# A change to a kernel

A Trainium2 kernel in Tile. Each change is traced through the code before it is run; then its result is given, and at the end why.

## The inputs

From the reference program:

~~~python
D_MODEL = 1024
BATCH = 1
SEQ = 512
DEPTH = 2
GRID_W = 64
CTX_LEN = 256
N_MIXERS = 4
HEAD_DIM = 64
GQA_HEADS = 16
GQA_KV_HEADS = 4
CONV_WIDTH = 31
DIFF_HEADS = 8
DIFF_V_DIM = 2 * HEAD_DIM
SWA_HEADS = 16
SWA_KV_HEADS = 4
WINDOW = 128
Q_BLOCK = 128
D_FF = 4 * D_MODEL
ROPE_THETA = 10000.0
EPS = 1e-6
NEG_INF = -1e30
kernel_name = 'hybrid_interleaved_dit_prefix_trunk'
_drawn_inputs = setup_inputs
def setup_inputs(seed: int = 0) -> dict:
    key = jax.random.key(seed)
    ks = iter(jax.random.split(key, 48))
    D = D_MODEL
    def nrm(shape, scale):
        return jax.random.normal(next(ks), shape, jnp.float32) * scale
    def gain(shape):
        return 1.0 + nrm(shape, 0.02)
    nA, nB, nC, nD = (_n_layers_of(m) for m in range(N_MIXERS))
    gqa_w = (GQA_HEADS + 2 * GQA_KV_HEADS) * HEAD_DIM
    swa_w = (SWA_HEADS + 2 * SWA_KV_HEADS) * HEAD_DIM
    return {
        'x': nrm((BATCH, SEQ, D), 1.0),
        'c': nrm((BATCH, D), 1.0),
        'ctx': nrm((BATCH, CTX_LEN, D), 1.0),
        'c_ctx': nrm((D,), 1.0),
        'norm1_g': gain((DEPTH, D)),
        'norm2_g': gain((DEPTH, D)),
        'mod_w': nrm((DEPTH, D, 6 * D), 0.5 * D ** -0.5),
        'mod_b': nrm((DEPTH, 6 * D), 0.02),
        'mlp_up': nrm((DEPTH, D, D_FF), D ** -0.5),
        'mlp_down': nrm((DEPTH, D_FF, D), D_FF ** -0.5),
        'gqa_w_qkv': nrm((nA, D, gqa_w), D ** -0.5),
        'gqa_q_g': gain((nA, HEAD_DIM)),
        'gqa_k_g': gain((nA, HEAD_DIM)),
        'gqa_w_o': nrm((nA, GQA_HEADS * HEAD_DIM, D), (GQA_HEADS * HEAD_DIM) ** -0.5),
        'conv_w_pw1': nrm((nB, D, 2 * D), D ** -0.5),
        'conv_b_pw1': nrm((nB, 2 * D), 0.02),
        'conv_w_dw': nrm((nB, CONV_WIDTH, D), CONV_WIDTH ** -0.5),
        'conv_b_dw': nrm((nB, D), 0.02),
        'conv_ln_g': gain((nB, D)),
        'conv_ln_b': nrm((nB, D), 0.02),
        'conv_w_pw2': nrm((nB, D, D), D ** -0.5),
        'conv_b_pw2': nrm((nB, D), 0.02),
        'diff_w_qkv': nrm((nC, D, 3 * DIFF_HEADS * DIFF_V_DIM), D ** -0.5),
        'diff_q_g': gain((nC, HEAD_DIM)),
        'diff_k_g': gain((nC, HEAD_DIM)),
        'diff_lam_q1': nrm((nC, HEAD_DIM), 0.1),
        'diff_lam_k1': nrm((nC, HEAD_DIM), 0.1),
        'diff_lam_q2': nrm((nC, HEAD_DIM), 0.1),
        'diff_lam_k2': nrm((nC, HEAD_DIM), 0.1),
        'diff_subln_g': gain((nC, DIFF_V_DIM)),
        'diff_w_o': nrm((nC, DIFF_HEADS * DIFF_V_DIM, D), (DIFF_HEADS * DIFF_V_DIM) ** -0.5),
        'swa_w_qkv': nrm((nD, D, swa_w), D ** -0.5),
        'swa_q_g': gain((nD, HEAD_DIM)),
        'swa_k_g': gain((nD, HEAD_DIM)),
        'swa_sink': nrm((nD, SWA_HEADS), 0.5),
        'swa_w_o': nrm((nD, SWA_HEADS * HEAD_DIM, D), (SWA_HEADS * HEAD_DIM) ** -0.5),
    }
def setup_inputs(seed=0):
    import zlib
    import numpy as np
    out = dict(_drawn_inputs(seed))
    spreads = {}
    factors = {'ctx': 5.129,
     'norm1_g': 8.0,
     'norm2_g': 4.345,
     'gqa_q_g': 8.0,
     'gqa_k_g': 8.0,
     'conv_b_pw1': 64.0,
     'conv_b_dw': 64.0,
     'conv_ln_g': 64.0,
     'conv_ln_b': 64.0,
     'conv_b_pw2': 64.0}
    for name, (base, spread) in spreads.items():
        noise = np.random.default_rng([zlib.crc32(name.encode()), seed]).standard_normal(out[name].shape)
        drawn = base * np.exp(spread * noise) if base else spread * noise
        out[name] = jnp.asarray(drawn.astype(out[name].dtype))
    for name, factor in factors.items():
        out[name] = (out[name] * factor).astype(out[name].dtype)
    return out
~~~

## The kernel

This version passes the check below. Parts that the changes do not touch are left out, as marked.

~~~python
from contextlib import ExitStack
import numpy as np
import concourse.bass as bass
import concourse.tile as tile
from concourse import mybir
from concourse._compat import with_exitstack
F32 = mybir.dt.float32
F32R = mybir.dt.float32r
AF = mybir.ActivationFunctionType
ALU = mybir.AluOpType
AX = mybir.AxisListType
PSUM = bass.MemoryType.PSUM
P = 128
D = 1024
NT = D // P
SEQ = 512
CTX = 256
DFF = 4096
HD = 64
NH = 16
NKV = 4
NKEY = CTX + SEQ
NKT = NKEY // P
TAPS = 31
PAD = TAPS // 2
EPS = 1e-6
NPH = 4
NGRP = D * NPH // P
NBLK = 7
SHUF = 2
OFFJ = 6
LASTD = 3
KVCUT = [2, 3, 4]
NU = 16
SPLIT = (3,)
POOLW = (11, 12, 13, 43, 44, 56)
WOT = ((4, 4, 0), (0, 0, 0))
FULL = [t for t in range(NKT) if t not in SPLIT]
B0 = 1
SHORT = (0, 1, 2, 4)
def taps_of(blocks):
    return [(NPH * sh + d + PAD, d, sh) for sh in range(-4, 5) for d in range(1 - NPH, NPH)
# ... lines 43 to 49 stand in the diff
    POFF[_n] = (_o, _w)
# ... lines 51 to 57 stand in the diff
    COFF[_n] = (_o, _w)
    _o += _w
NCST = _o
@with_exitstack
def trunk(ctx: ExitStack, tc: tile.TileContext, par, cst, xT, cT, modp, modt, wqkv, wo, up, down, pw1, wtoe, pw2, out):
    nc = tc.nc
    pers = ctx.enter_context(tc.tile_pool(name="pers", bufs=1))
    wraw = ctx.enter_context(tc.tile_pool(name="wraw", bufs=2))
    whl = ctx.enter_context(tc.tile_pool(name="whl", bufs=4))
    sm = ctx.enter_context(tc.tile_pool(name="sm", bufs=4))
    tp = ctx.enter_context(tc.tile_pool(name="tp", bufs=1))
    def tmp(n=512, dt=F32):
        return tp.tile([P, n], dt, tag="t", name="t", bufs=6)
    ps = ctx.enter_context(tc.tile_pool(name="ps", bufs=1, space=PSUM))
    rr = [0]
    def mm_bank():
        i = rr[0] % 5
        rr[0] += 1
        if i < 3:
            return ps.tile([P, 512], F32, tag="mm", name="mm", bufs=3)
        return ps.tile([P, 512], F32, tag="pv", name="pv", bufs=2)
    def sn_bank():
        return ps.tile([P, 512], F32, tag="sn", name="sn", bufs=3)
    def ms_bank():
        return ps.tile([P, 512], F32, tag="sn", name="sn", bufs=3)
    par_t = pers.tile([P, NPAR], F32, name="par_t")
    nc.sync.dma_start(par_t, par)
    def pcol(name, i=0, n=1):
        o, _ = POFF[name]
# ... lines 87 to 93 stand in the diff
    nc.vector.memset(inv_d, 1.0 / D)
    ones_r = pers.tile([P, P], F32R, name="ones_r")
    nc.scalar.copy(ones_r, ones)
    def act_set(name):
        tc.keep_in_program_order(nc.scalar.preload_act_table_set(name))
    act_set("natural_log_exp_and_others")
    sil = pers.tile([P, NT, 2], F32, name="sil")
    sil4 = pers.tile([P, NT * 4 + 96], F32R, name="sil4")
    nc.vector.memset(sil4[:, NT * 4:].bitcast(F32), 0.0)
    s4 = sil4[:, 0:NT * 4].rearrange("p (k q) -> p k q", q=4)
    cc = pcol("cc", 0, 16).rearrange("p (k q) -> p k q", q=2)
    nc.scalar.activation(sil, cc, AF.Exp, scale=-1.0)
    nc.vector.tensor_scalar(out=sil, in0=sil, scalar1=1.0, scalar2=None, op0=ALU.add)
    nc.vector.reciprocal(out=sil, in_=sil)
    nc.vector.tensor_tensor(out=sil, in0=sil, in1=cc, op=ALU.mult)
    nc.scalar.copy(s4[:, :, 0:2], sil)
    nc.vector.tensor_tensor(out=s4[:, :, 2:4], in0=sil, in1=s4[:, :, 0:2].bitcast(F32), op=ALU.subtract)
    hh, hl = [], []
    spare = [pers.tile([P, SEQ], F32, tag=f"{n}{j}", name="m2") for j in range(4, NT) for n in ("hh", "hl")]
    extra = [None, 0]
    def split_parts(raw, pos):
        res = []
        pool = whl
        if extra[0] is not None and pos < extra[1] and pos // 2 % 2 == 0:
            pool = extra[0]
        def part(i, eng=nc.gpsimd if pos in POOLW else nc.vector):
            hi = pool.tile([P, 1024], F32R, tag="whi", name="whi", bufs=4)
            lo = pool.tile([P, 1024], F32R, tag="wlo", name="wlo", bufs=4)
            r = raw[:, i * 1024:(i + 1) * 1024]
            nc.scalar.copy(hi, r)
            eng.tensor_tensor(out=lo, in0=r, in1=hi.bitcast(F32), op=ALU.subtract)
            res.append((hi, lo))
        def at(o, n):
            hi, lo = res[o // 1024]
            o %= 1024
            return hi[:, o:o + n], lo[:, o:o + n]
        return lambda *e: part(0, *e), lambda *e: part(1, *e), at
    def split(raw, pos):
        first, second, at = split_parts(raw, pos)
        first()
        second()
        return at
    wlist = []
# ... lines 137 to 161 left out
    wpos = [0]
    def w_load():
        raw = wraw.tile([P, 2048], F32, tag="raw", name="raw")
        nc.sync.dma_start(raw, wlist[wpos[0]])
        wpos[0] += 1
        return raw, wpos[0] - 1
# ... lines 168 to 177 left out
    def rsqrt_small(v, n):
        s = sm.tile([P, 8], F32, tag="s1", name="s1")
        nc.scalar.activation(s[:, :n], v, AF.Ln)
        r0 = sm.tile([P, 8], F32, tag="s2", name="s2")
        nc.scalar.activation(r0[:, :n], s[:, :n], AF.Exp, scale=-0.5)
        t = sm.tile([P, 8], F32, tag="s3", name="s3")
        nc.vector.tensor_tensor(out=t[:, :n], in0=r0[:, :n], in1=r0[:, :n], op=ALU.mult)
        nc.vector.scalar_tensor_tensor(out=t[:, :n], in0=t[:, :n], scalar=-0.5, in1=v, op0=ALU.mult, op1=ALU.mult)
        r = sm.tile([P, 8], F32, tag="s4", name="s4")
        nc.vector.scalar_tensor_tensor(out=r[:, :n], in0=t[:, :n], scalar=1.5, in1=r0[:, :n], op0=ALU.add, op1=ALU.mult)
        return r
# ... lines 189 to 195 left out
        v = sm.tile([P, 8], F32, tag="s0", name="s0")
# ... lines 197 to 203 left out
        nc.tensor.matmul(rb, lhsT=ones, rhs=dg[:, :nt * P], start=True, stop=True)
    class SqAcc:
# ... lines 206 to 208 left out
        def add(self, src, hf):
# ... lines 210 to 216 left out
    def norm_half(sq, hf, A, B):
        if hf == 0:
            norm_half.sn = [sn_bank(), sn_bank()]
        rb = norm_half.sn[hf][:, 0:256]
# ... lines 221 to 223 left out
    def pair_gemm(evac, after, ticks=(0, 0, 0)):
# ... lines 225 to 246 left out
        nc.tensor.matmul(acc, lhsT=ahi, rhs=bhi, start=first, stop=False)
        nc.tensor.matmul(acc, lhsT=ahi, rhs=blo, start=False, stop=False)
        nc.tensor.matmul(acc, lhsT=alo, rhs=bhi, start=False, stop=last)
# ... lines 250 to 259 left out
            raw = wraw.tile([P, 1024], F32, tag="mraw", name="mraw", bufs=2)
# ... lines 261 to 294 left out
        for _ in range(k):
# ... lines 296 to 315 left out
        at[key] = (ah, al)
    def mlp(l, after):
        final = after is None
        sq = SqAcc(nc.vector)
        with tc.tile_pool(name=f"mlp{l}", bufs=1) as mp:
            at = {}
            extra[0], extra[1] = mp, mlp_end[l]
            for kind, g in mlp_order():
# ... lines 324 to 338 left out
                elif g < 7 or final:
                    for i in range(2):
                        w = w_next()
                        for m in range(4):
# ... lines 343 to 345 left out
                            parts = [slice(0, SEQ)]
                            if g == 7 and j == NT - 1:
                                parts = HS
                            for hs in parts:
                                acc = mm_bank()
# ... lines 351 to 357 left out
                else:
                    ws = [w_next(1), w_next(1)]
                    w_prefetch(2)
                    for hf in range(2):
                        hs = HS[hf]
                        for j in range(NT):
                            acc = mm_bank()
# ... lines 365 to 369 left out
                            sq.add(x[j][:, hs], hf)
                        after(sq, hf)
            extra[0] = None
    with ExitStack() as st0:
        ap = st0.enter_context(tc.tile_pool(name="ap", bufs=1))
        def mod_load(b, v, dst):
            res = []
            o = 0
            for t in dst:
                n = t.shape[1]
                nc.sync.dma_start(t, modp[b * 2 + v][:, o:o + n])
                res += [t[:, q:q + 512] for q in range(0, n, 512)]
                o += n
            return res
        def q4_pair():
            return [ap.tile([P, 1024], F32, tag="q4", name="mraw0", bufs=4) for _ in range(2)]
        mvq = {}
        def mod_prep(b, v, qs):
            for q in qs:
                raw = mraw0[b][v][q]
                hi = ap.tile([P, 512], F32R, tag="u", name="mhi", bufs=NU)
                lo = ap.tile([P, 512], F32R, tag="u", name="mlo", bufs=NU)
                nc.scalar.copy(hi, raw)
                eng = nc.vector if q % 2 or (b, v, q) == (0, 1, 2) else nc.gpsimd
                last = eng.tensor_tensor(out=lo, in0=raw, in1=hi.bitcast(F32), op=ALU.subtract)
                if eng is nc.gpsimd:
                    mvq["pool"] = last
                mvq[b, v, q] = hi, lo
        def mod_mv(b, v, qs):
            pr = mrow(b, v)[0:96]
            for q in qs:
                for e in range(2):
                    k = 2 * q + e
                    for i, w in enumerate(mvq[b, v, q]):
# ... lines 404 to 416 stand in the diff
            return row_bank[:, v * 256:(v + 1) * 256]
        def mod_fin(b, v):
            rw = tmp()[0:4, 0:256]
            nc.scalar.copy(rw, mrow(b, v)[0:4])
            o = 8 + 8 * b + 4 * v
            for i in range(2):
                nc.tensor.matmul(col_bank[:, o + 2 * i:o + 2 * i + 2], lhsT=rw[:, i * P:(i + 1) * P], rhs=sel,
                                 start=True, stop=True)
            nc.vector.tensor_tensor(out=ab[:, b, v], in0=col_bank[:, o:o + 4].rearrange("p (i c) -> p i c", c=2),
# ... lines 426 to 494 stand in the diff
                    w1, w2 = wkv[j // 4](j % 4 * 512, 512)
                    if t < 2:
                        a, c = hc[j][:, 0, t * P:(t + 1) * P], hc[j][:, 1, t * P:(t + 1) * P]
                    else:
# ... lines 499 to 576 stand in the diff
                                    in1=sil[:, 4 * i:4 * i + 4, 0:1].to_broadcast([P, 4, P]), op=ALU.mult)
            sb = sn_bank()
            nc.tensor.matmul(sb, lhsT=ones, rhs=dg, start=True, stop=True)
            nc.scalar.copy(sbc[:, i * 512:(i + 1) * 512], sb)
        tq = ap.tile([P, 4, 2, HD], F32, name="tq")
        tk = ap.tile([P, 4, 2, HD], F32, name="tk")
        for t_, gname in ((tk, "kg"), (tq, "qg")):
            go = COFF[gname][0]
            for ci, cn in enumerate(("cos", "sin")):
                co = COFF[cn][0]
                for hf in range(2):
                    with tc.issue_after(mvq["pool"].ins):
                        nc.gpsimd.tensor_tensor(
                            out=t_[:, :, ci, hf * 32:(hf + 1) * 32],
                            in0=cst_t[:, co:co + 128].rearrange("p (t d) -> p t d", t=4),
                            in1=cst_t[:, go + hf * 32:go + (hf + 1) * 32].unsqueeze(1).to_broadcast([P, 4, 32]),
                            op=ALU.mult)
        kg = cst_t[:, COFF["kg"][0]:COFF["kg"][0] + HD]
        def vview(t):
            return t.rearrange("p t (a b d) -> p t a b d", a=2, b=3)
        vt = ap.tile([P, len(FULL), 6 * HD], F32, tag="vt", name="vt")
        nc.gpsimd.memset(vview(vt)[:, :, :, 1, :], 1.0)
        if SPLIT:
            vh = ap.tile([P, len(SPLIT), 6 * HD], F32R, name="vh")
            vl = ap.tile([P, len(SPLIT), 6 * HD], F32R, name="vl")
            nc.gpsimd.memset(vview(vh)[:, :, :, 1, :].bitcast(F32), 1.0)
            nc.gpsimd.memset(vview(vl)[:, :, :, 1, :].bitcast(F32), 0.0)
        knat = []
        for t in range(NKT // 2):
            kt2 = ap.tile([P, 2, NKV, HD], F32, tag="u", name="knat", bufs=NU)
            knat += [kt2[:, 0], kt2[:, 1]]
# ... lines 608 to 620 stand in the diff
            n = nh * HD
            raw = tmp()
            nc.scalar.copy(raw[:, :n], acc[:, :n])
            m = []
            for ci, (eng, src) in enumerate(((nc.vector, acc), (nc.gpsimd, raw))):
                t = raw if ci else tmp()
                tv = t[:, :n].rearrange("p (h d) -> p h d", d=HD)
                eng.tensor_tensor(out=tv, in0=src[:, :n].rearrange("p (h d) -> p h d", d=HD),
                                  in1=tab[:, ci].unsqueeze(1).to_broadcast([P, nh, HD]), op=ALU.mult)
                m.append(tv)
            nc.vector.tensor_tensor(out=dst[:, :, 0:32], in0=m[0][:, :, 0:32], in1=m[1][:, :, 32:64], op=ALU.subtract)
            nc.vector.tensor_tensor(out=dst[:, :, 32:64], in0=m[1][:, :, 0:32], in1=m[0][:, :, 32:64], op=ALU.add)
        def scale_heads(dst, r, nh):
            return nc.gpsimd.tensor_tensor(out=dst, in0=dst, in1=r[:, :nh].unsqueeze(2).to_broadcast([P, nh, HD]), op=ALU.mult)
        def qkv_gemm(acc, hi_of, lo_of, ws):
            for half in range(2):
                for kk in range(4):
                    k = half * 4 + kk
                    w1, w2 = ws[half](kk * 512, 512)
                    nc.tensor.matmul(acc, lhsT=hi_of(k), rhs=w1, start=k == 0, stop=False)
                    nc.tensor.matmul(acc, lhsT=hi_of(k), rhs=w2, start=False, stop=False)
# ... lines 642 to 648 stand in the diff
            else:
                rope(acc, NKV, tk[:, t - 2], knat[t])
# ... lines 651 to 662 stand in the diff
                    tps = sn_bank()
                    for t in range(3):
                        nc.tensor.transpose(out=tps[:, t * P:(t + 1) * P],
                                            in_=knat[b * 3 + t][:, 2 * pr:2 * pr + 2, :].rearrange("p h d -> p (h d)"),
                                            identity=ident)
                    ks = slice(b * 384, (b + 1) * 384)
                    for e in range(2):
                        kv = 2 * pr + e
                        src = tps[e * HD:(e + 1) * HD, 0:384]
                        nc.scalar.copy(k1[kv][0:HD, ks], src)
                        nc.scalar.copy(k1[kv][HD:2 * HD, ks], src)
                        nc.vector.tensor_tensor(out=k2[kv][0:HD, ks], in0=src, in1=k1[kv][0:HD, ks].bitcast(F32),
                                                op=ALU.subtract)
            for kv in range(NKV):
                nc.gpsimd.memset(k2[kv][HD:HD + 2].bitcast(F32), 1.0)
# ... lines 678 to 681 left out
        def q_prep(pr):
            tps = ms_bank()
            for tt in range(4):
                nc.tensor.transpose(out=tps[:, tt * P:(tt + 1) * P],
                                    in_=qnat[tt][:, 2 * pr:2 * pr + 2, :].rearrange("p h d -> p (h d)"),
                                    identity=ident)
            qt[pr] = ap.tile([P, SEQ], F32, tag="u", name="qt", bufs=NU)
            nc.scalar.copy(qt[pr], tps)
        def q_copy(pr, e):
            q1 = ap.tile([P, SEQ], F32R, tag="u", name="q1", bufs=NU)
            q2 = ap.tile([P, SEQ], F32R, tag="u", name="q2", bufs=NU)
            src = qt[pr][e * HD:(e + 1) * HD]
            nc.vector.tensor_copy(q2[0:HD], src)
            nc.scalar.copy(q1[0:HD], src)
            nc.vector.tensor_tensor(out=q1[HD:2 * HD], in0=src, in1=q2[0:HD].bitcast(F32), op=ALU.subtract)
            qs[2 * pr + e] = (q1, q2)
        def row_max(h, tt):
            q1, _ = qs[h]
            kv = h // 4
            if tt == 0:
                nmx[h] = sm.tile([P, 4, 2], F32, tag="nm", name="nm")
            for b in range(2):
                sn = sn_bank()
                nc.tensor.matmul(sn[:, :384], lhsT=q1[:, tt * P:(tt + 1) * P], rhs=k1[kv][:, b * 384:(b + 1) * 384],
                                 start=True, stop=True)
                nc.vector.tensor_reduce(out=nmx[h][:, tt, b:b + 1], in_=sn[:, :384], op=ALU.max, axis=AX.X)
        def max_diag(h):
            nm = sm.tile([P, 4], F32, tag="nn", name="nn")
            nc.vector.tensor_reduce(out=nm, in_=nmx.pop(h), op=ALU.max, axis=AX.X, negate=True)
            dg = tmp(512, F32R)
            nc.vector.tensor_tensor(
                out=dg.rearrange("p (t q) -> p t q", t=4), in0=ident.unsqueeze(1).to_broadcast([P, 4, P]),
                in1=nm.unsqueeze(2).to_broadcast([P, 4, P]), op=ALU.mult)
            return dg
        def max_row(h, dg):
            mb = ms_bank()
            nc.tensor.matmul(mb, lhsT=ones_r, rhs=dg, start=True, stop=True)
            nc.scalar.copy(qs[h][1][HD:HD + 1], mb[HD:HD + 1])
        for c in range(2):
            ws = [w_next(), w_next(1 - c)]
# ... lines 722 to 728 stand in the diff
                if c == 1 and tt == 0:
                    k_prep()
                    q_prep(0)
                    q_copy(0, 0)
                    q_copy(0, 1)
                if c == 1 and tt == 1:
                    for h in range(2):
                        for t in range(4):
                            row_max(h, t)
                        max_row(h, max_diag(h))
        def scores(h, t):
            q1, q2 = qs[h]
            kv = h // 4
            s = ps.tile([P, 512], F32, tag="mm", name="mm", bufs=3)
            nc.tensor.matmul(s, lhsT=k1[kv][:, t * P:(t + 1) * P], rhs=q1, start=True, stop=False)
            nc.tensor.matmul(s, lhsT=k2[kv][0:HD + 1, t * P:(t + 1) * P], rhs=q2[0:HD + 1], start=False, stop=True)
            p_ = ap.tile([P, SEQ], F32, tag="u", name="pp", bufs=NU)
            nc.scalar.activation(p_, s, AF.Exp, scale=1.0 / 8.0)
            if t not in SPLIT:
                return p_, None
            hl_ = whl.tile([P, 1024], F32R, tag="whi" if SPLIT.index(t) % 2 else "wlo", name="phl")
            nc.scalar.activation(hl_[:, 0:512], s, AF.Exp, scale=1.0 / 8.0)
            return p_, hl_
        def split_p(p_, hl_):
            if hl_ is not None:
                nc.vector.tensor_tensor(out=hl_[:, 512:1024], in0=p_, in1=hl_[:, 0:512].bitcast(F32), op=ALU.subtract)
        def weigh(h, t, pv, p_, hl_):
            kv = h // 4
            i = (kv // 2 * 3 + kv % 2) * HD
            if hl_ is None:
                f = FULL.index(t)
                nc.tensor.matmul(pv, lhsT=vt[:, f, i:i + P], rhs=p_, start=t == 0, stop=t == NKT - 1)
            else:
                f = SPLIT.index(t)
# ... lines 763 to 767 left out
        def finish(g, h, pv):
# ... lines 769 to 777 left out
            if e == 1:
# ... lines 779 to 786 left out
                def scale():
                    nc.vector.scalar_tensor_tensor(out=ou, in0=ou, scalar=-1.0, in1=rd, op0=ALU.mult, op1=ALU.mult)
                def hi():
                    nc.scalar.copy(hh[j], ou)
                def lo():
# ... lines 792 to 804 left out
                        pvs[h] = ps.tile([P, 512], F32, tag="pv", name="pv", bufs=2)
# ... lines 806 to 838 left out
    def proj_residual(l, v, after):
        sq = SqAcc(nc.vector)
# ... lines 841 to 859 left out
    with ExitStack() as st1:
# ... lines 861 to 863 left out
        nc.vector.tensor_tensor(out=gb, in0=mcol[:, mod_slot(1, 2)], in1=pcol("bpw2", 0, 8), op=ALU.mult)
# ... lines 865 to 874 left out
        i32 = cst_t[:, COFF["i32"][0]:COFF["i32"][0] + 32]
        def end_taps(j, dst):
            src = ugs[j].rearrange("p (s i) -> p s i", s=NPH)
# ... lines 878 to 883 left out
                nc.vector.scalar_tensor_tensor(out=dst[:, so, io], in0=src[:, si, ii], scalar=pcol("wend", j * len(ALL_ENDS) + n),
                                               in1=dst[:, so, io], op0=ALU.mult, op1=ALU.add)
        def conv(j):
            u = us[j]
            cv = ps.tile([P, 512], F32, tag="pv", name="pv", bufs=2)
# ... lines 889 to 909 left out
            for s in range(NPH):
                for gq in range(4):
                    ch = slice(gq * 32, (gq + 1) * 32)
                    dst, src = zj[ch, s * P:(s + 1) * P], cvs[gq][s * 32:(s + 1) * 32, gq * P:(gq + 1) * P]
                    if last and gq < LASTD:
                        nc.vector.scalar_tensor_tensor(out=dst, in0=src, scalar=pcol("bdw", j)[ch],
                                                       in1=off[ch, s * P:(s + 1) * P], op0=ALU.add, op1=ALU.add)
# ... lines 917 to 951 left out
        for j in range(NT):
# ... lines 953 to 968 left out
            nc.vector.scalar_tensor_tensor(out=ug, in0=accs[0], scalar=pcol("bpw1", j), in1=sg, op0=ALU.add, op1=ALU.mult)
            ugs.append(ug)
            for gq in range(4):
                for s in range(NPH):
                    dst, src = u[s * 32:(s + 1) * 32, gq, 4:P + 4], ug[gq * 32:(gq + 1) * 32, s * P:(s + 1) * P]
# ... lines 974 to 998 left out
        for hf in range(2):
# ... lines 1000 to 1003 left out
            nc.vector.tensor_tensor(out=t, in0=t, in1=var, op=ALU.mult)
            nc.vector.scalar_tensor_tensor(out=r0, in0=t, scalar=-3.0, in1=r0, op0=ALU.add, op1=ALU.mult)
            for j in range(NT):
                n = z[j][:, hs]
                nc.vector.tensor_tensor(out=n, in0=n, in1=md[:, hs], op=ALU.subtract)
                nc.vector.scalar_tensor_tensor(out=n, in0=n, scalar=-0.5, in1=r0, op0=ALU.mult, op1=ALU.mult)
                v = tmp(256)
                nc.scalar.activation(v, n, AF.Silu, bias=pcol("lnb", j), scale=pcol("lng", j))
                nc.scalar.copy(hh[j][:, hs], v)
                nc.gpsimd.tensor_tensor(out=hl[j][:, hs], in0=v, in1=hh[j][:, hs].bitcast(F32), op=ALU.subtract)
# ... lines 1014 to 1016 left out
def _layout(inp):
    f = np.float32
    a = {k: np.asarray(v) for k, v in inp.items()}
    def cols(v):
        return np.ascontiguousarray(v.reshape(-1, P).T)
    par = np.zeros((P, NPAR), f)
    def put(name, v):
        o, w = POFF[name]
        par[:, o:o + w] = v
    cc = np.stack([a["c"].reshape(NT, P), a["c_ctx"].reshape(NT, P)], axis=2)
    put("cc", cc.transpose(1, 0, 2).reshape(P, 16))
    b01 = a["mod_b"][0][:2 * D].reshape(2, 4, 2, P)[::-1]
    put("b01", b01.transpose(3, 1, 0, 2).reshape(P, 16))
    put("modb", cols(a["mod_b"]))
    put("n1g", cols(a["norm1_g"]))
    put("n2g", cols(a["norm2_g"]))
    put("bpw1", cols(a["conv_b_pw1"]))
    put("bdw", cols(a["conv_b_dw"]))
    put("lng", cols(a["conv_ln_g"]))
    put("lnb", cols(a["conv_ln_b"]))
    put("bpw2", cols(a["conv_b_pw2"]))
# ... lines 1038 to 1044 stand in the diff
    inv = (f(1.0) / np.power(f(10000.0), np.arange(0, 32, 2, dtype=f) / f(32))).astype(f)
    ang = np.concatenate([row[:, None] * inv, col[:, None] * inv], axis=-1).astype(f)
    for n, t in (("cos", np.cos(ang)), ("sin", np.sin(ang))):
        o, w = COFF[n]
        cst[:, o:o + w] = t.astype(f).reshape(P, 128)
    for n, k in (("qg", "gqa_q_g"), ("kg", "gqa_k_g")):
        o, w = COFF[n]
        cst[:, o:o + w] = a[k][0][perm][None, :]
    def fm(v):
        return np.ascontiguousarray(v.T.reshape(NT, P, -1).transpose(1, 0, 2))
    def ktile(w, n):
        kt = w.shape[0] // P
        return w.reshape(kt, P, -1, n).transpose(2, 1, 0, 3).reshape(-1, P, kt * n)
# ... lines 1058 to 1060 left out
    modp = np.ascontiguousarray(np.stack([sc, sh], axis=1).reshape(8, P, 2048))
    mv = [(0, 2), (0, 3), (0, 4), (0, 5)] + [(1, v) for v in range(6)]
    modt = np.stack([mw[l][:, v * D:(v + 1) * D].T.reshape(4, 2, P, D).transpose(0, 2, 1, 3).reshape(4, P, 2048)
                     for l, v in mv])
    hperm = np.concatenate([h * HD + perm for h in range(NH + NKV)] + [np.arange((NH + NKV) * HD, (NH + 2 * NKV) * HD)])
    wq = a["gqa_w_qkv"][0][:, hperm]
    wqkv = wq.reshape(2, 4, P, 3, 512).transpose(3, 0, 2, 1, 4).reshape(3, 2, P, 2048)
    upw = np.stack([ktile(a["mlp_up"][l], 256) for l in range(2)])
    dn = a["mlp_down"].reshape(2, 8, 4, P, 2, 512).transpose(0, 1, 4, 3, 2, 5).reshape(2, 8, 2, P, 2048)
    w1 = a["conv_w_pw1"][0].reshape(NT, P, 2, NT, P).transpose(3, 1, 0, 2, 4).reshape(NT, P, 2048)
    cst[:, COFF["i32"][0]:] = np.tile(np.eye(32, dtype=f), (NPH, 1))
    wd = a["conv_w_dw"][0]
    wt = np.zeros((NPH, 32, NGRP, NBLK, NPH), f)
# ... lines 1074 to 1089 left out
def kernel(**inputs):
# ... lines 1091 to 1095 left out
    for name in _ORDER:
        v = lay[name]
        arrays[f"in_{name}_dram"] = v
        args.append(nc.dram_tensor(f"in_{name}_dram", v.shape, mybir.dt.from_np(v.dtype), kind="ExternalInput").ap())
    args.append(nc.dram_tensor("out_0_dram", (P, NT, SEQ), F32, kind="ExternalOutput").ap())
# ... lines 1101 to 1105 left out
~~~

## The check

Each version is built for the chip and then run in the instruction-level simulator with its race detector on. The run must end, and the outputs must be finite and agree with the reference within bounds. A version can fail by a data race, a semaphore race, a deadlock, NaN or inf, wrong values, a read of memory that it has not written, or a refusal by the build. The simulator fills memory that was never written with NaN and refuses most reads of bytes that still belong to an earlier tile. Tile gives a tile its slot at its first write; tiles of one tag take their slots in the order in which the code first writes them, while other ready work may be reordered; a deadlock over slots is found when the kernel is built.

## Change 1, to the kernel above

~~~diff
--- before.py
+++ after.py
@@ -43,7 +43,7 @@
             if sh + 4 in blocks and 0 <= NPH * sh + d + PAD < TAPS]
 ENDS = taps_of([0, 8])
 ALL_ENDS = ENDS + taps_of([B0])
-PAR = [("cc", 16), ("b01", 16), ("modb", 96), ("n1g", 16), ("n2g", 16), ("bpw1", 16), ("bdw", 8), ("lng", 8), ("lnb", 8), ("bpw2", 8), ("wend", NT * len(ALL_ENDS))]
+PAR = [("cc", 16), ("sel", 2), ("mask", 2), ("b01", 16), ("modb", 96), ("n1g", 16), ("n2g", 16), ("bpw1", 16), ("bdw", 8), ("lng", 8), ("lnb", 8), ("bpw2", 8), ("wend", NT * len(ALL_ENDS))]
 POFF = {}
 _o = 0
 for _n, _w in PAR:
@@ -51,7 +51,7 @@
     _o += _w
 NPAR = _o
 HS = [slice(0, 256), slice(256, 512)]
-CST = [("ident", P), ("sel", 2), ("cos", 4 * 32), ("sin", 4 * 32), ("qg", HD), ("kg", HD), ("i32", 32)]
+CST = [("ident", P), ("cos", 4 * 32), ("sin", 4 * 32), ("qg", HD), ("kg", HD), ("i32", 32)]
 COFF = {}
 _o = 0
 for _n, _w in CST:
@@ -87,7 +87,7 @@
         return par_t[:, o + i:o + i + n]
     cst_t = pers.tile([P, NCST], F32, name="cst_t")
     ident = cst_t[:, 0:P]
-    sel = cst_t[0:4, P:P + 2]
+    sel = pcol("sel", 0, 2)[0:4]
     ones = pers.tile([P, P], F32, name="ones")
     nc.vector.memset(ones, 1.0)
     inv_d = pers.tile([P, P], F32, name="inv_d")
@@ -404,13 +404,19 @@
                         nc.tensor.matmul(pr, lhsT=sil4[:, 4 * k:4 * k + 96], rhs=w[:, e * 256:(e + 1) * 256],
                                          start=k == 0 and i == 0, stop=k == NT - 1 and i == 1)
         ab = pers.tile([P, 4, 2, 2, 2], F32, name="ab")
-        kv_last = sn_bank()
+        kv_acc = [mm_bank() for _ in range(3)]
+        def pv_bank():
+            return ps.tile([P, 512], F32, tag="pv", name="pv", bufs=2)
+        rbc = pv_bank()
+        kv_acc.append(pv_bank())
+        rr[0] = 5
+        rbx = sn_bank()
         col_bank = sn_bank()
         row_bank = ms_bank()
-        n1h = pers.tile([P, 8], F32, name="n1h")
-        nc.vector.tensor_scalar(out=n1h, in0=pcol("n1g", 0, 8), scalar1=-0.5, scalar2=None, op0=ALU.mult)
         eps_t = pers.tile([P, 1], F32, name="eps_t")
         nc.vector.memset(eps_t, EPS)
+        sh4 = pers.tile([P, 4 * 4 + 96], F32R, name="sh4")
+        nc.gpsimd.memset(sh4[:, 16:].bitcast(F32), 0.0)
         def mrow(b, v):
             if v == 0 and b % 2:
                 return col_bank[:, 256:512]
@@ -426,69 +432,87 @@
                                     in1=pcol("b01", 4 * b + 2 * v, 2).unsqueeze(2).to_broadcast([P, 2, 2]), op=ALU.add)
             if v == 0:
                 nc.vector.scalar_tensor_tensor(out=ab[:, b, 0], in0=ab[:, b, 0], scalar=1.0,
-                                               in1=n1h[:, 2 * b:2 * b + 2].unsqueeze(2).to_broadcast([P, 2, 2]),
+                                               in1=pcol("n1g", 2 * b, 2).unsqueeze(2).to_broadcast([P, 2, 2]),
                                                op0=ALU.add, op1=ALU.mult)
-        def wide_rstd(acc, n, r):
+            else:
+                nc.vector.tensor_scalar(out=ab[:, b, 1], in0=ab[:, b, 1], scalar1=-0.5, scalar2=None, op0=ALU.mult)
+        def wide_rinv(acc, n, r):
             s = tmp()[:, :n]
             nc.scalar.activation(s, acc, AF.Ln, bias=eps_t)
             nc.scalar.activation(r, s, AF.Exp, scale=-0.5)
             t = tmp()[:, :n]
-            def fine():
-                nc.vector.tensor_tensor(out=t, in0=r, in1=r, op=ALU.mult)
-                yield
-                nc.vector.scalar_tensor_tensor(out=t, in0=acc, scalar=EPS, in1=t, op0=ALU.add, op1=ALU.mult)
-                yield
-                nc.vector.scalar_tensor_tensor(out=r, in0=t, scalar=-3.0, in1=r, op0=ALU.add, op1=ALU.mult)
-                yield
-            return fine()
-        cx, cx2 = [], []
-        for i in range(4):
+            nc.vector.tensor_tensor(out=t, in0=r, in1=r, op=ALU.mult)
+            nc.vector.scalar_tensor_tensor(out=t, in0=acc, scalar=EPS, in1=t, op0=ALU.add, op1=ALU.mult)
+            nc.vector.scalar_tensor_tensor(out=r, in0=t, scalar=-3.0, in1=r, op0=ALU.add, op1=ALU.mult)
+            nc.vector.scalar_tensor_tensor(out=r, in0=acc, scalar=EPS, in1=r, op0=ALU.add, op1=ALU.mult)
+        cx, cx2, x0 = [], [], []
+        def load_c(i):
             t = ap.tile([P, 2 * CTX], F32, tag="u", name="cx", bufs=NU)
             nc.sync.dma_start(t, cT[:, i * 2 * CTX:(i + 1) * 2 * CTX])
             cx2.append(t)
-            cx += [t[:, 0:CTX], t[:, CTX:2 * CTX]]
-        x0 = []
-        for j in range(NT):
+            cx.extend([t[:, 0:CTX], t[:, CTX:2 * CTX]])
+        def load_x(j):
             t = ap.tile([P, SEQ], F32, tag="kk", name="x0", bufs=8)
             nc.sync.dma_start(t, xT[:, j])
             x0.append(t)
+        mraw0 = [[None, None] for _ in range(4)]
         raw0 = wraw.tile([P, 2048], F32, tag="raw", name="raw")
-        mraw0 = [[mod_load(0, v, q4_pair()) for v in range(2)]]
+        early = [whl.tile([P, 1024], F32, tag=tag, name="m1", bufs=4) for tag in ("whi", "wlo")]
+        for b in range(2):
+            mraw0[b][0] = mod_load(b, 0, q4_pair())
+            load_c(b)
+            load_x(2 * b)
+            load_x(2 * b + 1)
+            nc.sync.dma_start(raw0[:, b * 1024:(b + 1) * 1024], wlist[0][:, b * 1024:(b + 1) * 1024])
+        wpos[0] = 1
+        for b in range(2, 4):
+            load_c(b)
+            load_x(2 * b)
+            load_x(2 * b + 1)
+        mraw0[2][0] = mod_load(2, 0, spare[0:4])
+        mraw0[2][1] = mod_load(2, 1, spare[4:8])
+        raw1 = w_load()
+        mraw0[0][1] = mod_load(0, 1, [wraw.tile([P, 1024], F32, tag="mraw", name="mraw", bufs=2) for _ in range(2)])
+        mraw0[1][1] = mod_load(1, 1, q4_pair())
+        mraw0[3][0] = mod_load(3, 0, q4_pair())
+        mraw0[3][1] = mod_load(3, 1, early)
         nc.sync.dma_start(cst_t, cst)
-        nc.sync.dma_start(raw0[:, 0:1024], wlist[0][:, 0:1024])
-        nc.sync.dma_start(raw0[:, 1024:2048], wlist[0][:, 1024:2048])
-        wpos[0] = 1
-        early = [whl.tile([P, 1024], F32, tag=tag, name="m1", bufs=4) for tag in ("whi", "wlo")]
-        mraw0.append([mod_load(1, 0, [wraw.tile([P, 1024], F32, tag="mraw", name="mraw", bufs=2) for _ in range(2)]),
-                      mod_load(1, 1, early)])
-        raw1 = w_load()
-        for b in (2, 3):
-            mraw0.append([mod_load(b, 0, spare[4 * b - 8:4 * b - 4]), mod_load(b, 1, q4_pair())])
         rbc_s = ap.tile([P, CTX], F32, name="rbc_s")
         rbx_s = ap.tile([P, SEQ], F32, tag="vt", name="rbx_s")
         hc = [None] * NT
         wkv = []
-        work, ts_ = [], []
-        def mod_t(b):
-            del work[:], ts_[:]
+        for j in range(NT):
+            hh.append(None)
+            hl.append(None)
+        def targets(b, kinds="cx"):
+            work = []
             for j in (2 * b, 2 * b + 1):
-                hh.append(pers.tile([P, SEQ], F32R, tag=f"hh{j}", name=f"hh{j}"))
-                hl.append(pers.tile([P, SEQ], F32R, tag=f"hl{j}", name=f"hl{j}"))
-                h = ap.tile([P, 2, CTX], F32R, tag="u", name="hc", bufs=NU)
-                hc[j] = h
-                work.append((cx[j], rbc_s, CTX, h[:, 0], h[:, 1], ab[:, b, 0, j % 2, 1:2], ab[:, b, 1, j % 2, 1:2]))
+                if hh[j] is None:
+                    hh[j] = pers.tile([P, SEQ], F32R, tag=f"hh{j}", name=f"hh{j}")
+                    hl[j] = pers.tile([P, SEQ], F32R, tag=f"hl{j}", name=f"hl{j}")
+                if "c" in kinds:
+                    h = ap.tile([P, 2, CTX], F32R, tag="u", name="hc", bufs=NU)
+                    hc[j] = h
+                    work.append((cx[j], rbc_s, CTX, h[:, 0], h[:, 1], ab[:, b, 0, j % 2, 1:2], ab[:, b, 1, j % 2, 1:2]))
                 work.append((x0[j], rbx_s, SEQ, hh[j], hl[j], ab[:, b, 0, j % 2, 0:1], ab[:, b, 1, j % 2, 0:1]))
+            return work
+        def scaled(b):
+            for src, rb, n, hi, lo, A, B in targets(b):
+                nc.scalar.activation(hi, src, AF.Identity, scale=A)
+                nc.vector.scalar_tensor_tensor(out=lo, in0=src, scalar=A, in1=hi.bitcast(F32), op0=ALU.mult, op1=ALU.subtract)
+        def shifted(b, kinds="cx"):
+            work = targets(b, kinds)
+            ts_ = []
             for src, rb, n, hi, lo, A, B in work:
                 t = tmp()
-                nc.vector.scalar_tensor_tensor(out=t[:, :n], in0=src, scalar=A, in1=rb[:, :n], op0=ALU.mult, op1=ALU.mult)
+                nc.scalar.activation(t[:, :n], src, AF.Identity, scale=A)
                 ts_.append(t)
-        def mod_hl():
             for t, (src, rb, n, hi, lo, A, B) in zip(ts_, work):
-                nc.scalar.activation(hi, t[:, :n], AF.Identity, bias=B)
+                nc.vector.scalar_tensor_tensor(out=t[:, :n], in0=rb, scalar=B, in1=t[:, :n], op0=ALU.mult, op1=ALU.add)
             for t, (src, rb, n, hi, lo, A, B) in zip(ts_, work):
-                nc.vector.scalar_tensor_tensor(out=lo, in0=t[:, :n], scalar=B, in1=hi.bitcast(F32),
-                                               op0=ALU.add, op1=ALU.subtract)
-        kv_mm = []
+                nc.scalar.copy(hi, t[:, :n])
+            for t, (src, rb, n, hi, lo, A, B) in zip(ts_, work):
+                nc.vector.tensor_tensor(out=lo, in0=t[:, :n], in1=hi.bitcast(F32), op=ALU.subtract)
         def kv_gemm(b, ts_):
             for t in ts_:
                 for j in (2 * b, 2 * b + 1):
@@ -499,78 +523,103 @@
                         a, c = hh[j][:, (t - 2) * P:(t - 1) * P], hl[j][:, (t - 2) * P:(t - 1) * P]
                     nc.tensor.matmul(kv_acc[t], lhsT=a, rhs=w1, start=j == 0, stop=False)
                     nc.tensor.matmul(kv_acc[t], lhsT=a, rhs=w2, start=False, stop=False)
-                    kv_mm.append(nc.tensor.matmul(kv_acc[t], lhsT=c, rhs=w1, start=False, stop=j == NT - 1))
+                    nc.tensor.matmul(kv_acc[t], lhsT=c, rhs=w1, start=False, stop=False)
+        def squares(src):
+            for s_ in src:
+                sq = tmp()
+                nc.scalar.activation(sq, s_, AF.Square)
+                if s_ is src[0]:
+                    tot = sq
+                else:
+                    nc.vector.tensor_tensor(out=tot, in0=tot, in1=sq, op=ALU.add)
+            return tot
+        rcol = pers.tile([P, 8], F32, name="rcol")
+        ecol = pers.tile([P, 8], F32, name="ecol")
+        def stats():
+            tot = squares(cx2)
+            for e in range(2):
+                nc.tensor.matmul(rbc[:, :CTX], lhsT=inv_d, rhs=tot[:, e * CTX:(e + 1) * CTX], start=e == 0, stop=e == 1)
+            for t in range(2):
+                for e in range(2):
+                    nc.tensor.matmul(col_bank[:, t:t + 1], lhsT=tot[:, e * CTX + t * P:e * CTX + (t + 1) * P],
+                                     rhs=inv_d[:, 0:1], start=e == 0, stop=e == 1)
+            tot = squares(x0)
+            nc.tensor.matmul(rbx, lhsT=inv_d, rhs=tot, start=True, stop=True)
+            for t in range(4):
+                nc.tensor.matmul(col_bank[:, t + 2:t + 3], lhsT=tot[:, t * P:(t + 1) * P], rhs=inv_d[:, 0:1],
+                                 start=True, stop=True)
+            wide_rinv(rbx, SEQ, rbx_s)
+            wide_rinv(rbc[:, 0:CTX], CTX, rbc_s)
+        def stat_cols():
+            v = sm.tile([P, 8], F32, tag="s0", name="s0")
+            nc.vector.tensor_scalar(out=v[:, :NKT], in0=col_bank[:, 0:NKT], scalar1=EPS, scalar2=None, op0=ALU.add)
+            nc.vector.tensor_scalar(out=ecol[:, :NKT], in0=v[:, :NKT], scalar1=EPS, scalar2=None, op0=ALU.mult)
+            r = rsqrt_small(v[:, :NKT], NKT)
+            nc.vector.tensor_copy(rcol[:, :NKT], r[:, :NKT])
+        def sh_cols(b):
+            s = sh4[:, 8 * b:8 * b + 8].rearrange("p (i q) -> p i q", q=4)
+            nc.vector.tensor_copy(s[:, :, 0:2], ab[:, b, 1])
+            nc.vector.tensor_tensor(out=s[:, :, 2:4], in0=ab[:, b, 1], in1=s[:, :, 0:2].bitcast(F32), op=ALU.subtract)
+        def rinv_rows(rb, n, c):
+            m = pcol("mask", c)
+            l = ap.tile([P, 512], F32R, tag="u", name="lr", bufs=NU)
+            nc.scalar.activation(l[0:68, :n], rb[0:68], AF.Identity, scale=m[0:68])
+            nc.vector.scalar_tensor_tensor(out=l[64:68, :n], in0=rb[64:68], scalar=m[64:68],
+                                           in1=l[64:68, :n].bitcast(F32), op0=ALU.mult, op1=ALU.subtract)
+            return [l[0:68, t * P:(t + 1) * P] for t in range(n // P)]
+        def shift_rows():
+            for j in range(4):
+                for i, w in enumerate(wkv[0](j * 512, 512)):
+                    nc.tensor.matmul(row_bank[0:96], lhsT=sh4[:, 4 * j:4 * j + 96], rhs=w,
+                                     start=j == 0 and i == 0, stop=j == 3 and i == 1)
+            s_r = ap.tile([P, 512], F32R, tag="u", name="sr", bufs=NU)
+            nc.gpsimd.memset(s_r.bitcast(F32), 0.0)
+            nc.scalar.copy(s_r[0:4], row_bank[0:4])
+            nc.scalar.copy(s_r[64:68], row_bank[0:4])
+            nc.vector.tensor_tensor(out=s_r[32:36], in0=row_bank[0:4], in1=s_r[0:4].bitcast(F32), op=ALU.subtract)
+            return s_r
         ET = mybir.EngineType
         with tc.manual_schedule(engines={ET.PE, ET.Activation, ET.DVE, ET.Pool}):
-            rbc, rbx = mm_bank(), mm_bank()
-            for src in (cx2, x0):
-                for s_ in src:
-                    sq = tmp()
-                    nc.scalar.activation(sq, s_, AF.Square)
-                    if s_ is src[0]:
-                        tot = sq
-                    else:
-                        nc.vector.tensor_tensor(out=tot, in0=tot, in1=sq, op=ALU.add)
-                if src is cx2:
-                    for e in range(2):
-                        nc.tensor.matmul(rbc[:, :CTX], lhsT=inv_d, rhs=tot[:, e * CTX:(e + 1) * CTX], start=e == 0, stop=e == 1)
-                else:
-                    nc.tensor.matmul(rbx, lhsT=inv_d, rhs=tot, start=True, stop=True)
-            for _ in wide_rstd(rbc[:, 0:CTX], CTX, rbc_s):
-                pass
-            mod_prep(0, 0, (0, 1))
-            mod_mv(0, 0, (0, 1))
-            mod_prep(0, 0, (2, 3))
-            mod_mv(0, 0, (2, 3))
-            fine = wide_rstd(rbx, SEQ, rbx_s)
-            for q in range(4):
-                mod_prep(0, 1, (q,))
-                next(fine, None)
-            mod_fin(0, 0)
-            mod_mv(0, 1, (0, 1, 2, 3))
             parts = split_parts(raw0, 0)
-            parts[0](nc.gpsimd)
             wkv.append(parts[2])
-            mod_t(0)
-            mod_fin(0, 1)
-            mod_hl()
-            kv_acc = [mm_bank() for _ in range(5)] + [kv_last]
-            mod_prep(1, 0, (0, 1))
-            mod_prep(1, 0, (2, 3))
-            mod_prep(1, 1, (0, 1))
-            parts[1](nc.gpsimd)
-            kv_gemm(0, range(2))
-            mod_mv(1, 0, (0, 1, 2, 3))
-            mod_mv(1, 1, (0, 1))
-            mod_prep(1, 1, (2, 3))
-            kv_gemm(0, range(2, 3))
-            mod_fin(1, 0)
-            mod_t(1)
-            mod_mv(1, 1, (2, 3))
-            kv_gemm(0, range(3, 4))
-            mod_fin(1, 1)
-            mod_hl()
-            wkv.append(split(*raw1))
-            kv_gemm(0, range(4, NKT))
-            for b in range(1, 4):
-                if b < 3:
-                    mod_prep(b + 1, 0, range(4))
-                    mod_prep(b + 1, 1, range(4))
-                cut = [0] + KVCUT + [NKT]
-                steps = [range(cut[i], cut[i + 1]) for i in range(4)]
-                kv_gemm(b, steps[0])
-                if b < 3:
-                    mod_mv(b + 1, 0, range(4))
-                    kv_gemm(b, steps[1])
-                    mod_fin(b + 1, 0)
-                    mod_t(b + 1)
-                    mod_mv(b + 1, 1, range(4))
-                    kv_gemm(b, steps[2])
-                    mod_fin(b + 1, 1)
-                    mod_hl()
-                    kv_gemm(b, steps[3])
-                else:
-                    kv_gemm(b, range(cut[1], NKT))
+            for b in range(2):
+                mod_prep(b, 0, range(4))
+                mod_mv(b, 0, range(4))
+                mod_fin(b, 0)
+                scaled(b)
+                parts[b](nc.gpsimd)
+                kv_gemm(b, range(4))
+            stats()
+            kv_acc.append(pv_bank())
+            kv_acc.append(sn_bank())
+            for b in range(2):
+                kv_gemm(b, range(4, NKT))
+            for v in range(2):
+                mod_prep(2, v, range(4))
+                mod_mv(2, v, range(4))
+                mod_fin(2, v)
+            parts = split_parts(*raw1)
+            wkv.append(parts[2])
+            parts[0]()
+            shifted(2)
+            kv_gemm(2, range(3))
+            stat_cols()
+            for b, v in ((0, 1), (1, 1), (3, 0), (3, 1)):
+                mod_prep(b, v, range(4))
+                mod_mv(b, v, range(4))
+                mod_fin(b, v)
+                if b < 2:
+                    sh_cols(b)
+            parts[1]()
+            kv_gemm(2, range(3, NKT))
+            shifted(3)
+            l_r = rinv_rows(rbc_s, CTX, 1) + rinv_rows(rbx_s, SEQ, 0)
+            s_r = shift_rows()
+            kv_gemm(3, range(NKT))
+            shifted(0, "x")
+            shifted(1, "x")
+            for t in range(NKT):
+                nc.tensor.matmul(kv_acc[t], lhsT=l_r[t], rhs=s_r[0:68], start=False, stop=True)
         for i in range(2):
             dg = tmp()
             nc.vector.tensor_tensor(out=dg.rearrange("p (k q) -> p k q", k=4), in0=ident.unsqueeze(1).to_broadcast([P, 4, P]),
@@ -608,13 +657,13 @@
         qnat = [ap.tile([P, NH * HD], F32, tag="q4", name="qnat", bufs=4).rearrange("p (h d) -> p h d", d=HD) for t in range(4)]
         k1 = [ap.tile([P, NKEY], F32R, tag="kk", name=f"k1_{i}", bufs=8) for i in range(NKV)]
         k2 = [ap.tile([P, NKEY], F32R, tag="kk", name=f"k2_{i}", bufs=8) for i in range(NKV)]
-        def head_rstd(acc, nh):
+        def head_rstd(acc, nh, t):
             s = tmp()
             nc.scalar.activation(s[:, :nh * HD], acc[:, :nh * HD], AF.Square)
             ss = sm.tile([P, 8], F32, tag="s0", name="s0")
             nc.vector.tensor_reduce(out=ss[:, :nh], in_=s[:, :nh * HD].rearrange("p (h d) -> p h d", d=HD),
                                     op=ALU.add, axis=AX.X)
-            nc.vector.tensor_scalar(out=ss[:, :nh], in0=ss[:, :nh], scalar1=1.0 / HD, scalar2=EPS,
+            nc.vector.tensor_scalar(out=ss[:, :nh], in0=ss[:, :nh], scalar1=1.0 / HD, scalar2=ecol[:, t:t + 1],
                                     op0=ALU.mult, op1=ALU.add)
             return rsqrt_small(ss[:, :nh], nh)
         def rope(acc, nh, tab, dst):
@@ -642,7 +691,7 @@
                     nc.tensor.matmul(acc, lhsT=lo_of(k), rhs=w1, start=False, stop=k == NT - 1)
         for t in range(NKT):
             acc = kv_acc[t]
-            r = head_rstd(acc, NKV)
+            r = head_rstd(acc, NKV, t)
             if t < 2:
                 nc.vector.tensor_tensor(out=knat[t], in0=acc[:, :256].rearrange("p (h d) -> p h d", d=HD),
                                         in1=kg.unsqueeze(1).to_broadcast([P, NKV, HD]), op=ALU.mult)
@@ -651,12 +700,13 @@
             scale_heads(knat[t], r, NKV)
             vv = acc[:, 256:512].rearrange("p (a b d) -> p a b d", a=2, b=2)
             if t in FULL:
-                nc.scalar.copy(vview(vt)[:, FULL.index(t), :, 0::2, :], vv)
+                nc.scalar.activation(vview(vt)[:, FULL.index(t), :, 0::2, :], vv, AF.Identity, scale=rcol[:, t:t + 1])
             else:
                 for a in range(2):
                     h_, l_ = (vview(w)[:, SPLIT.index(t), a, 0::2, :] for w in (vh, vl))
-                    nc.scalar.copy(h_, vv[:, a])
-                    nc.vector.tensor_tensor(out=l_, in0=vv[:, a], in1=h_.bitcast(F32), op=ALU.subtract)
+                    nc.scalar.activation(h_, vv[:, a], AF.Identity, scale=rcol[:, t:t + 1])
+                    nc.vector.scalar_tensor_tensor(out=l_, in0=vv[:, a], scalar=rcol[:, t:t + 1], in1=h_.bitcast(F32),
+                                                   op0=ALU.mult, op1=ALU.subtract)
         def k_prep():
             for pr in range(2):
                 for b in range(2):
@@ -722,7 +772,7 @@
             for tt in range(4):
                 acc = mm_bank()
                 qkv_gemm(acc, lambda k: hh[k][:, tt * P:(tt + 1) * P], lambda k: hl[k][:, tt * P:(tt + 1) * P], ws)
-                r = head_rstd(acc, 8)
+                r = head_rstd(acc, 8, tt + 2)
                 dst = qnat[tt][:, c * 8:(c + 1) * 8]
                 rope(acc, 8, tq[:, tt], dst)
                 last_scale = scale_heads(dst, r, 8)
@@ -1038,7 +1088,9 @@
     perm = np.concatenate([np.arange(0, HD, 2), np.arange(1, HD, 2)])
     cst = np.zeros((P, NCST), f)
     cst[:, :P] = np.eye(P, dtype=f)
-    cst[:4, P:P + 2] = np.tile(np.eye(2, dtype=f), (2, 1))
+    par[:4, POFF["sel"][0]:POFF["sel"][0] + 2] = np.tile(np.eye(2, dtype=f), (2, 1))
+    for o in (0, 32, 64):
+        par[o:o + 4, POFF["mask"][0]:POFF["mask"][0] + 2] = np.tile(np.eye(2, dtype=f), (2, 1))
     rows = SEQ // 64
     row = np.repeat(np.arange(rows, dtype=f), 64)
     col = np.tile(np.arange(64, dtype=f), rows)
~~~

### Trace

1. The diff, in order.
   - PAR gains `sel` and `mask`; CST loses `sel`, and `sel` becomes `pcol("sel", 0, 2)[0:4]`.
   - PSUM handles: `kv_acc` becomes 3 mm + 1 pv, later + 1 pv + 1 sn; `rbc` takes pv, `rbx` takes sn. `sh4` is added and `n1h` goes.
   - `mod_fin` drops the -0.5 from A and puts it on B; `wide_rinv` replaces `wide_rstd`.
   - The load order and the destinations of `mraw0` change.
   - New helpers: `scaled`, `shifted`, `stats`, `stat_cols`, `sh_cols`, `rinv_rows`, `shift_rows`; `kv_gemm` no longer stops.
   - The manual block is rewritten, `head_rstd` takes `ecol`, V is scaled by `rcol`, and the host writes `sel` and `mask` into `par`.

2. Parameters. Is any column read unwritten? `par = np.zeros(...)` covers all columns, and one DMA fills `par_t`. `sel` has rows 0..3 = eye(2) twice, as before. `ident` stays at 0:P, and the other CST offsets come from COFF. Closed.

3. PSUM slots. mm (3): `kv_acc[0..2]`. pv (2): `kv_acc[3]` is first written in `kv_gemm(0, range(4))`, `rbc` in `stats()`. `kv_acc[4]` is a third pv tile, first written after `stats()`; the last reader of `rbc` is `wide_rinv(rbc[:, 0:CTX], ...)` inside `stats()`, earlier in program order. sn (3): `row_bank`, `col_bank`, `rbx`; `kv_acc[5]` is the fourth and follows the last read of `rbx`, also in `stats()`. Later `sb = sn_bank()` can use the banks of `row_bank` and `col_bank`, whose last accesses are `shift_rows` and `mod_fin(3, 1)`. The held banks never exceed 8.

4. Written bits. Does a `start` in `col_bank` break an open group? `stats()` comes after `mod_fin(1, 0)`, so no vector product is open. Columns 0 and 1 each take e=0 then e=1 back to back; columns 2..5 are single matmuls. `mod_fin` writes from 8 + 8b + 4v, at most columns 36:40, and odd b with v=0 uses 256:512. Before `stat_cols()` only (2,0) and (2,1) run, and they write columns 24:32. The Trainium skill's PSUM page says `first_mm` clears bits, not data, so columns 0:6 keep their values.

5. The kv groups. `start=j == 0` opens each of six private banks. t=0..3 open at b=0; t=4,5 open in the second loop, whose b=0 pass starts at j=0. b=2 is covered by `range(3)` then `range(3, NKT)`, b=3 whole. Each group ends in `lhsT=l_r[t], rhs=s_r[0:68]` with stop=True. `l_r` has 2 + 4 slices, matching six t.

6. Signs. The Newton step leaves r = -2/σ; the new last line multiplies by acc + EPS, giving -2σ. B carries -0.5, so B·rb = shift·σ. A carries no factor, so A·x + shift·σ is σ times the normalised modulated input. Blocks 2,3 get this through `shifted`; blocks 0,1 get A·x only, and σ times shift·W must come from the final matmul.

7. The rank update. `sh_cols` puts hi in q=0,1 and lo in q=2,3; b=0 fills 0:8, b=1 fills 8:16, the memset fills 16:112. The last slice, j=3, is 12:108, inside 112. Rows 0..3 of `row_bank` then hold x-hi, ctx-hi, x-lo, ctx-lo. Mask column 1 picks rows 1,3 for context and column 0 picks 0,2. `l` is hi at 0:4 and 32:36, and hi minus-corrected lo at 64:68; `s_r` is hi, lo, hi. Rows between have zero in both operands: `s_r` is memset whole, and `l[0:68]` is written whole as finite times 0. No NaN enters. Starts are 0, 32 and 64.

8. Engine legality. `s_r[32:36]` has one PSUM input and one SBUF input. In `l[64:68]` both SBUF inputs start in the same quadrant. Pool touches only SBUF: the two memsets and the split subtractions. `wide_rinv` takes one PSUM tensor per VectorE instruction. The mix of an immediate and a [P,1] scalar in `head_rstd` uses an fp32 immediate and an fp32 pointer, both allowed forms.

9. Heads. The mean square of the scaled head is v times the true one, so the epsilon must be v·EPS, which is `ecol`. `stat_cols` sets columns 0..5; Q uses tt + 2, matching the x columns written at t + 2. K is scale-free after this. V is multiplied by `rcol` = v^-0.5, in both the FULL and split branches. Q reads `hh` after `shifted(0, "x")` and `shifted(1, "x")`, so all eight blocks carry the σ factor. The overwrite follows every kv_gemm read of blocks 0,1 in code, and Tile tracks that write-after-read.

10. Weights. `parts[0]` fills `res[0]`, j=0,1, before kv_gemm(0); `parts[1]` serves j=2,3. For raw1, `parts[0]()` precedes kv_gemm(2) and `parts[1]()` precedes kv_gemm(3). `shift_rows` reads `wkv[0]` for j=0..3, still live.

11. whi/wlo, four slots each: early 1, raw0 2, raw1 first 1, raw1 second 1 = 5. The fifth is written after `mod_prep(3, 1)`, the last reader of `early`. Is there a cycle at the load? The DMA of `early` stands after mod_load(3,0), whose q4 slots need `mod_prep(1, 0)`, which follows `parts[0]` on ScalarE, which must take whi after `early`. That would close only if the sync queue kept code order. It is outside `manual_schedule`'s engine set, so the ready `early` DMA may go ahead of the blocked q4 one. No tag order ties q4 to whi.

12. Other tags. u (16): cx 4, one mod_prep 8, hc 2 = 14 at b=0; at b=1 the peak is 4 + 8 + earlier hc's, whose t<2 reads are already issued. q4: pairs (0,0),(1,0) fill four; (1,1) follows the release of (0,0). `spare[0:4]` and `[4:8]` are consumed before `shifted(2)` rewrites hh4..hl5 and `shifted(3)` hh6..hl7. t (6): `shifted` holds four. The `q4` loads apart, each wait points to an earlier instruction.

13. Space: `sh4` adds 448 bytes, `rcol` and `ecol` little more, less `n1h`; the total cannot be formed. Uses of the removed names in omitted lines cannot be seen.

14. Forecast: the riskiest new access is the `early` load behind the blocked q4 loads, closed by the sync queue being outside the manual set. The next is the 68-row update, closed by the full memset and mask. No fault followed from the printed lines, so a pass is expected, with the load order as the residual doubt.

Verdict before the run: it passes the check (chance of passing: 77 in 100).

### Result

The version passed the check.

## Why change 1 passed

A near version deadlocked:

~~~text
DeadlockException: Deadlock detected!
Tile mraw_1600 (needed by I-1601, InstDMACopy from kernel.py::261) is waiting for a slot of tag 'mraw' (without tag= or offset=, a tile's tag is its name) of pool 'wraw' (bufs=2); all of that tag's slots are held by mraw_166, mraw_167.
Tile raw_1037 (needed by I-1038, InstDMACopy from kernel.py::165) is waiting for a slot of tag 'raw' (without tag= or offset=, a tile's tag is its name) of pool 'wraw' (bufs=2); all of that tag's slots are held by raw_1027, raw_164.
[cut]
~~~

From that version to this one:

~~~diff
--- before.py
+++ after.py
@@ -599,5 +599,7 @@
                 mod_mv(2, v, range(4))
                 mod_fin(2, v)
-            wkv.append(split(*raw1))
+            parts = split_parts(*raw1)
+            wkv.append(parts[2])
+            parts[0]()
             shifted(2)
             kv_gemm(2, range(3))
@@ -609,4 +611,5 @@
                 if b < 2:
                     sh_cols(b)
+            parts[1]()
             kv_gemm(2, range(3, NKT))
             shifted(3)
~~~

The easiest place to break is the pool `whl`, four slots each for `whi` and `wlo` (`bufs=4`). The `early` pair takes one of each; splitting `raw0` takes two; the first half of `raw1` takes the fourth. The second half needs a fifth, so it can be written only once `early` is released. The last reader of `early` is `mod_prep(3, 1)`, in the loop `for b, v in ((0, 1), (1, 1), (3, 0), (3, 1))`. This version places `parts[1]()` after that loop.

The near version ran `wkv.append(split(*raw1))`, both halves, before that loop. Inside `tc.manual_schedule`, ScalarE keeps code order, so the copy into the fifth `whi` tile waits for reads queued behind it. The message fits: `mraw_166, mraw_167` are likely the `mod_load(0, 1, ...)` tiles, unread because `mod_prep(0, 1)` comes later, and `raw_164` is likely `raw1`, held by its unread half. The printed part names `mraw` and `raw`; no `whi` line is shown, so that link comes from counting slots in the code. The rule is the task's: a slot is given at first write, in code order within a tag. The second half is first used at j=6, in `kv_gemm(3, ...)`, so delaying it is safe.

On a chip. No chip run of this version is shown, and a pass in the simulator leaves that open.

The trace in hindsight. Step 11 decided it: five tiles against four slots, with the fifth written after `mod_prep(3, 1)`. That is the line the near version lacks. Step 14 nevertheless ranked the `early` load behind blocked q4 loads as riskiest; the pass settles that this order builds.

Step 4 is false in "Before `stat_cols()` only (2,0) and (2,1) run": (0,0) and (1,0) also run, writing columns 8:12 and 16:20. Only (2,0) and (2,1) run between `stats()` and `stat_cols()`; all miss 0:6, so its conclusion stands.

Step 11 rested on an assumed freedom of the sync queue, and step 13 left the space total and unseen uses of removed names open. The pass settles these for the build.

To carry over. When a preload borrows slots of a tag that a manually ordered block also fills, count the tag's tiles in first-write order, and, where the tag's other slots are still held, check that the one exceeding `bufs` is written after the borrowed tile's last read on those ordered engines.
